# A change to a kernel

A Trainium2 kernel in raw Bass. Each change is traced through the code before it is run; then its result is given, and at the end why.

## The inputs

From the reference program:

~~~python
D_MODEL = 2048
BATCH = 1
SEQ = 256
DEPTH = 1
CHUNK = 64
N_META = 16
CONV_WIDTH = D_MODEL // 2
CONV_GROUPS = 8
CONV_KERNEL = 31
HEAD_DIM = 128
N_DELTA_HEADS = (D_MODEL // 2) // HEAD_DIM
DELTA_WIDTH = N_DELTA_HEADS * HEAD_DIM
SHORT_CONV = 4
MIX_WIDTH = CONV_WIDTH + DELTA_WIDTH
N_GROUPS = 4
EXPERTS_PER_GROUP = 8
N_EXPERTS = N_GROUPS * EXPERTS_PER_GROUP
TOP_K = 2
D_EXPERT = 512
EPS = 1e-6
IN_COLS = 2 * CONV_WIDTH + 4 * DELTA_WIDTH + 2 * N_DELTA_HEADS
kernel_name = 'hybrid_conformer_deltanet_hmoe'
_drawn_inputs = setup_inputs
def setup_inputs(seed: int = 0) -> dict:
    key = jax.random.key(seed)
    ks = jax.random.split(key, 24)
    f32 = jnp.float32
    def nrm(k, shape, scale):
        return jax.random.normal(k, shape, f32) * scale
    dt = jnp.exp(jax.random.uniform(ks[9], (DEPTH, N_DELTA_HEADS), f32, math.log(1e-3), math.log(1e-1)))
    return {
        'x': nrm(ks[0], (BATCH, SEQ, D_MODEL), 1.0),
        'meta': nrm(ks[1], (N_META, D_MODEL), 1.0),
        'attn_norm': 1.0 + nrm(ks[2], (DEPTH, D_MODEL), 0.02),
        'w_in': nrm(ks[3], (DEPTH, D_MODEL, IN_COLS), D_MODEL ** -0.5),
        'conv_dw_w': nrm(ks[4], (DEPTH, CONV_KERNEL, CONV_WIDTH), CONV_KERNEL ** -0.5),
        'conv_dw_b': nrm(ks[5], (DEPTH, CONV_WIDTH), 0.02),
        'conv_ln_g': 1.0 + nrm(ks[6], (DEPTH, CONV_WIDTH), 0.02),
        'conv_ln_b': nrm(ks[7], (DEPTH, CONV_WIDTH), 0.02),
        'short_conv_w': nrm(ks[8], (DEPTH, SHORT_CONV, 3 * DELTA_WIDTH), SHORT_CONV ** -0.5),
        'a_log': jnp.log(jax.random.uniform(ks[10], (DEPTH, N_DELTA_HEADS), f32, 1.0, 16.0)),
        'dt_bias': dt + jnp.log(-jnp.expm1(-dt)),
        'delta_norm_g': 1.0 + nrm(ks[11], (DEPTH, HEAD_DIM), 0.02),
        'w_out': nrm(ks[12], (DEPTH, MIX_WIDTH, D_MODEL), MIX_WIDTH ** -0.5),
        'ffn_norm': 1.0 + nrm(ks[13], (DEPTH, D_MODEL), 0.02),
        'w_group': nrm(ks[14], (DEPTH, D_MODEL, N_GROUPS), D_MODEL ** -0.5),
        'b_group': nrm(ks[15], (DEPTH, N_GROUPS), 0.01),
        'w_router': nrm(ks[16], (DEPTH, D_MODEL, N_EXPERTS), D_MODEL ** -0.5),
        'b_router': nrm(ks[17], (DEPTH, N_EXPERTS), 0.01),
        'w_gate': nrm(ks[18], (DEPTH, N_EXPERTS, D_MODEL, D_EXPERT), D_MODEL ** -0.5),
        'w_up': nrm(ks[19], (DEPTH, N_EXPERTS, D_MODEL, D_EXPERT), D_MODEL ** -0.5),
        'w_down': nrm(ks[20], (DEPTH, N_EXPERTS, D_EXPERT, D_MODEL), D_EXPERT ** -0.5),
        'final_norm': 1.0 + nrm(ks[21], (D_MODEL,), 0.02),
    }
def setup_inputs(seed=0):
    import zlib
    import numpy as np
    out = dict(_drawn_inputs(seed))
    spreads = {}
    factors = {'attn_norm': 3.403,
     'conv_ln_g': 12.531,
     'conv_ln_b': 24.536,
     'delta_norm_g': 3.714,
     'ffn_norm': 2.875,
     'b_group': 177.141,
     'b_router': 5.294,
     'final_norm': 21.144,
     'conv_dw_b': 3.368}
    for name, (base, spread) in spreads.items():
        noise = np.random.default_rng([zlib.crc32(name.encode()), seed]).standard_normal(out[name].shape)
        drawn = base * np.exp(spread * noise) if base else spread * noise
        out[name] = jnp.asarray(drawn.astype(out[name].dtype))
    for name, factor in factors.items():
        out[name] = (out[name] * factor).astype(out[name].dtype)
    return out
~~~

## The kernel

This version passes the check below. Parts that the changes do not touch are left out, as marked.

~~~python
from contextlib import ExitStack
import concourse.bass as bass
import numpy as np
from concourse import mybir
F32 = mybir.dt.float32
I32 = mybir.dt.int32
U32 = mybir.dt.uint32
ALU = mybir.AluOpType
ACT = mybir.ActivationFunctionType
AX = mybir.AxisListType.X
P = 128
D = 2048
KD = D // P
META = 16
SEQ = 256
TT = SEQ // P
T = META + SEQ
# ... lines 18 to 29 left out
EPS = 1e-6
# ... lines 31 to 43 left out
def shape_constants():
# ... lines 45 to 56 left out
    for n, b in enumerate(LEVELS):
# ... lines 58 to 61 left out
def delta_events(engine, c):
# ... lines 63 to 67 left out
    if engine == "dve":
        return ["turn", "decay"] + (["att"] if c else []) + ["lvl0", "rhs"] + [h[1] for h in halves] + ["apply"] + \
            (["scale", "back"] if c else [])
# ... lines 71 to 89 left out
def tile_order():
    tiles, b = [], 0
    while b < len(BLOCKS):
        kind, first = BLOCKS[b]
        if kind == "b":
            tiles += [(k, first + j, b + i, j) for two in ((0, 1), (2, 3)) for i, k in enumerate("ba") for j in two]
# ... lines 96 to 103 left out
TILES = tile_order()
LAST_C = [max(n for n, tl in enumerate(TILES) if tl[0] == "c" and tl[1] % 8 // 4 == hh) for hh in range(2)]
LAST_V = [max(n for n, tl in enumerate(TILES) if tl[0] == "c" and tl[1] // 4 == 4 + hh) for hh in range(2)]
C_ORDER = [tl[1] for tl in TILES if tl[0] == "c"]
TILES_THROUGH = [1 + max(n for n, tl in enumerate(TILES) if tl[2] == b) for b in range(len(BLOCKS))]
# ... lines 109 to 113 left out
N_FIRST, N_ROWS, N_LATER = 2, 8, 10
PAUSE_AFTER = [{"turn": 1}] + [{"turn": 1, "decay": 1, "a1": 1, "apply": 1}] * 2
def step_slots():
    slots = [False] * (4 * len(TILES))
# ... lines 118 to 122 left out
                slots[q] = True
            q += 1 + PAUSE_AFTER[c].get(event, 0)
    return [slots[i:i + 4] for i in range(0, len(slots), 4)]
STEP_SLOTS = step_slots()
FIRST_STEP = LAST_V[0] + 2
def unused(kind, channel):
# ... lines 129 to 135 stand in the diff
DOWN_BANKS, LAST_DOWN_BANKS = (3, 4), (5, 6)
TAPS_BEFORE = 11
TAPS_BETWEEN = 2
def hybrid_kernel(nc, x, meta, attn_norm, w_in, conv_dw_w, conv_dw_b, conv_ln_g, conv_ln_b, short_conv_w,
                  a_log, dt_bias, delta_norm_g, w_out, ffn_norm, w_group, b_group, w_router, b_router,
                  w_gate, w_up, w_down, final_norm, cst_in, masks_in, out):
    with ExitStack() as ctx:
        def sb(name, cols, dt=F32):
            return ctx.enter_context(nc.sbuf_tensor(name, [P, cols], dt))
        def sem(name):
            return ctx.enter_context(nc.semaphore(name))
        ring = sb("ring", SLOTS * SLOT)
        region_h = sb("region_h", 4096)
        region_u = sb("region_u", KD * T)
        region_qy = sb("region_qy", QKV * (T + 3) + 8 * (HISTORY + T))
        region_s = sb("region_s", 1536)
        region_m = sb("region_m", 4096 + 4 * T + BANK)
# ... lines 153 to 156 left out
        w_ba = sb("w_ba", KD * 16 + 16)
        w_rt = sb("w_rt", KD * 36 + CAP - 36)
        g_ffn_pm = sb("g_ffn_pm", KD)
# ... lines 160 to 162 left out
        small = sb("small", 416)
        rounds_i = sb("rounds_i", 2, I32)
        idx_u = sb("idx_u", 32, U32)
        banks = [ctx.enter_context(nc.psum_tensor(f"bank{i}", [P, BANK], F32))[:, :] for i in range(8)]
        slot = [ring[:, SLOT * s:SLOT * (s + 1)] for s in range(SLOTS)]
        region_q, region_y = region_qy[:, 0:QKV * (T + 3)], region_qy[:, QKV * (T + 3):]
        gate_e, conv_acc = region_m[:, 4096:4096 + 2 * T], region_m[:, 4096 + 2 * T:4096 + 4 * T]
        lmask1 = region_m[:, 4096 + 4 * T:]
        big = [ring[:, BIG * i:BIG * (i + 1)] for i in range(6)] + [region_qy[:, BIG * i:BIG * (i + 1)] for i in range(2)]
        half_a, half_b, down_w = [big[0:2], big[4:6]], big[2:4], big[6:8]
        ident, upper, lower = cst[:, C_ID:C_ID + P], cst[:, C_UP:C_UP + P], cst[:, C_LOW:C_LOW + P]
        supper, ones = cst[:, C_SUP:C_SUP + P], cst[:, C_ONE:C_ONE + P]
        mask3 = masks[:, :].rearrange("p (l n) -> p l n", n=P)
        g_attn, g_ffn, g_delta = cols[:, 0:16], cols[:, 16:32], cols[:, 32:33]
        short_w = cols[:, 57:153].rearrange("p (j c) -> p j c", c=QKV)
# ... lines 178 to 185 stand in the diff
        glu = region_y.rearrange("p (c t) -> p c t", t=HISTORY + T)
        mixT = region_m[:, 0:4096].rearrange("p (c t) -> p c t", t=SEQ)
        def temp(n, base=region_h):
            return base[:, BANK * n:BANK * (n + 1)].rearrange("p (h n) -> p h n", h=4)
        k_tok, r_tok, scratch, decay, att, ug, x_inv, y_inv = (temp(n) for n in range(8))
# ... lines 191 to 194 left out
        h_res = region_h[:, :].rearrange("p (t n) -> p t n", t=TT)
        un = region_u[:, 0:4096].rearrange("p (t n) -> p t n", t=TT)
# ... lines 197 to 199 left out
        baT = region_s[:, 0:T]
# ... lines 201 to 203 left out
        logits_tok = [banks[2][:, SEQ + 36 * t:SEQ + 36 * (t + 1)] for t in range(TT)]
# ... lines 205 to 211 left out
        sel_g = region_m[:, 0:256].rearrange("p (t n) -> p t n", t=TT)
        sel_w = region_m[:, 256:512].rearrange("p (t n) -> p t n", t=TT)
        sel_wT = region_m[:, 512:768]
        fin_b = half_a[1][0][:, 0:D]
        junk2 = region_m[:, 768:2816]
        ssq = small[:, 0:3]
        rstd = small[:, 3:6]
        ba_tok = small[:, 8:56].rearrange("p (c n) -> p c n", c=3)
        beta = small[:, 56:80].rearrange("p (c n) -> p c n", c=3)
        gdec = small[:, 80:104].rearrange("p (c n) -> p c n", c=3)
        ta = small[:, 104:128].rearrange("p (c n) -> p c n", c=3)
        tb = small[:, 128:152].rearrange("p (c n) -> p c n", c=3)
        ea = small[:, 152:160]
        egs = small[:, 160:232].rearrange("p (c n) -> p c n", c=3)
        kk, rk, qq, rq = (small[:, 232 + 4 * i:236 + 4 * i] for i in range(4))
# ... lines 227 to 232 stand in the diff
        gi = small[:, 104:120].rearrange("p (t n) -> p t n", t=TT)
        gneg = small[:, 128:136].rearrange("p (t n) -> p t n", t=TT)
        gex = small[:, 136:144].rearrange("p (t n) -> p t n", t=TT)
        pg = small[:, 144:146]
        ngm = small[:, 146:148]
        es = small[:, 148:212].rearrange("p (t n) -> p t n", t=TT)
        ev = small[:, 212:228].rearrange("p (t n) -> p t n", t=TT)
        ei = small[:, 228:244].rearrange("p (t n) -> p t n", t=TT)
        dv = small[:, 244:246]
        ex = small[:, 246:248]
        w1 = small[:, 248:250]
        w2 = small[:, 250:252]
        oh1 = small[:, 252:316].rearrange("p (t n) -> p t n", t=TT)
        oh2 = small[:, 316:380].rearrange("p (t n) -> p t n", t=TT)
        cmx = small[:, 380:381]
        rnd = small[:, 381:384]
        ssh = small[:, 384:386]
        rsh = small[:, 386:388]
        idx3 = idx_u[:, :].rearrange("p (a t n) -> p a t n", a=2, t=TT)
        rank3 = masks[:, 0:TT * NE].rearrange("p (t n) -> p t n", t=TT)
        comb3 = masks[:, TT * NE:2 * TT * NE].rearrange("p (t n) -> p t n", t=TT)
        slot_full = [sem(f"slot_full{s}") for s in range(SLOTS)]
        slot_free = [sem(f"slot_free{s}") for s in range(SLOTS)]
        x_loaded0 = sem("x_loaded0")
        x_loaded1 = sem("x_loaded1")
        meta_loaded = sem("meta_loaded")
        first_loaded = sem("first_loaded")
# ... lines 260 to 265 left out
        rstd_ready = sem("rstd_ready")
# ... lines 267 to 269 left out
        b_full = sem("b_full")
        d_full = [[sem(f"d_full{x_}{i}") for i in range(2)] for x_ in range(2)]
        first_quarter = sem("first_quarter")
        b_half_free = sem("b_half_free")
        b_half_full = sem("b_half_full")
        a2_full = sem("a2_full")
# ... lines 276 to 283 stand in the diff
        ut_act = sem("ut_act")
        cols_turned = sem("cols_turned")
        cols_ready = sem("cols_ready")
        ba_done = sem("ba_done")
        ba_copied = sem("ba_copied")
        ba_turned = sem("ba_turned")
# ... lines 290 to 343 left out
        order_dve = sem("order_dve")
        order_act = sem("order_act")
        fin_act = sem("fin_act")
        fin_dve = sem("fin_dve")
        class Order:
            def __init__(self, eng, s):
                self.eng, self.s, self.n, self.base = eng, s, 0, 0
            def then(self, ins):
                ins.then_inc(self.s, 1)
                self.n += 1
                return ins
            def settle(self):
                self.eng.wait_ge(self.s, self.base + self.n)
        def b4(ap, n=P):
            return ap.unsqueeze(2).to_broadcast([ap.shape[0], 4, n])
        def m4(ap):
            return ap.unsqueeze(1).to_broadcast([ap.shape[0], 4, ap.shape[1]])
        bk = [b_[:, :].rearrange("p (h n) -> p h n", h=4) for b_ in banks]
        lnh = small[:, 388:389]
# ... lines 363 to 379 left out
        def _(sp):
            sp.dma_start(x_in[:, 0, :], x_v[:, 0, :]).then_inc(x_loaded0, 16)
            sp.dma_start(x_in[:, 1, :], x_v[:, 1, :]).then_inc(x_loaded1, 16)
# ... lines 383 to 452 left out
            def load_b_in_halves(u):
                for h in range(2):
# ... lines 455 to 458 left out
                    for v, view in enumerate((gate_v, up_v)):
                        sp.dma_start(half_b[v][:, 2048 * h:2048 * (h + 1)], view[u, 1][:, 2048 * h:2048 * (h + 1)]
                                     ).then_inc((b_half_full, b_full)[h], 16)
            def load_d(e, ahead, u):
                if isinstance(u, int) and u + ahead == 0:
                    sp.wait_ge(out_done, 4 * TT)
# ... lines 465 to 468 left out
            def load_last_d(u):
                sp.wait_ge(a_free, u + 1)
                sp.dma_start(half_a[0][1], down_v[NE - 1, 1]).then_inc(d_full[1][1], 16)
                for f, full in enumerate((d_full[1][0], last_quarter_full)):
# ... lines 473 to 489 left out
            for h in range(2):
                sp.wait_ge(first_quarter, h + 1)
                for v, view in enumerate((gate_v, up_v)):
# ... lines 493 to 495 left out
            for v, view in enumerate((gate_v, up_v)):
# ... lines 497 to 521 left out
            for n, i in enumerate(STORE_ORDER):
                if i in SCALED_BY_ACT:
                    sp.wait_ge(fin_scaled, SCALED_BY_ACT.index(i) + 1)
                else:
                    sp.wait_ge(fin_dve, [j for j in STORE_ORDER if j not in SCALED_BY_ACT].index(i) + 1)
                sp.dma_start(out_v[:, i // 4, column(i)], un[:, i // 4, column(i)]).then_inc(out_stored, 16)
            sp.wait_ge(out_stored, 16 * 4 * TT)
        @block.tensor
        def _(pe):
            mm, tr = nc.tensor.matmul, nc.tensor.transpose
            pe.wait_ge(warm_zeroed, 1)
            for _ in range(WARM):
# ... lines 534 to 552 stand in the diff
                tr(banks[7][:, 0:57], rows[0:57, 0:P], ident[0:57, 0:57])
                for i, (n, at) in enumerate(((96, 57), (124, 153), (124, 277))):
                    last = tr(banks[7][:, at:at + n], rows[0:n, P * (i + 1):P * (i + 2)], ident[0:n, 0:n])
                last.then_inc(cols_turned, 1)
            def gate_products():
                pe.wait_ge(later_loaded, 16 * N_LATER)
                pe.wait_ge(zeroed, 4)
                for k in range(KD):
                    side = 32 * (k % 4)
                    last = mm(banks[4][side:side + 32, 0:T], w_ba[:, 16 * k:16 * k + 32], uT[:, k, :],
                              start=k < 4, stop=k >= KD - 4)
                last.then_inc(ba_done, 1)
            def gate_turns():
                pe.wait_ge(ba_copied, 1)
                for c, (t0, m) in enumerate(CHUNKS):
                    last = mm(banks[5][0:m, 16 * c:16 * (c + 1)], baT[:, t0:t0 + m], fold4, start=True, stop=True)
                last.then_inc(ba_turned, 1)
            def decay_sums():
                pe.wait_ge(gate_dve, 6)
                for c, (t0, m) in enumerate(CHUNKS):
# ... lines 573 to 576 left out
                last.then_inc(gsum_done, 1)
            def project(n, b, j, width):
                if n >= 2:
                    pe.wait_ge((tile_read0, tile_read1)[n % 2], n // 2)
                for g in range(4):
                    s = 4 * (b % 3) + g
# ... lines 583 to 589 stand in the diff
                    for k in range(4):
                        last = mm(banks[n % 2][:, 0:width], slot[s][:, 512 * k + P * j:512 * k + P * (j + 1)],
                                  uT[:, 4 * g + k, T - width:T], start=g == k == 0, stop=g == k == 3)
                    if g == 3:
                        last.then_inc(tile_done, 1)
                    elif j == 3:
                        last.then_inc(slot_free[s], 1)
                    yield
            def delta():
                pe.wait_ge(gexp_ready, 9)
                prev = None
                for g in GROUPS:
# ... lines 602 to 609 left out
                    for j, h in heads:
                        tr(bk[2][0:m, j, :], k_(h), ident)
                        tr(bk[3][0:m, j, :], v_(h), ident)
                        if c:
                            tr(bk[4][0:m, j, :], q_(h), ident)
# ... lines 615 to 628 left out
                    for j, h in heads:
                        last = tr(bk[3][0:m, j, 0:m], lmask[0][0:m, j, 0:m], ident[0:m, 0:m])
# ... lines 631 to 637 left out
                    for v in range(1, n_levels(c)):
                        pe.wait_ge(delta_pool, POOL_AT[(g, f"mask{v}")])
                        pe.wait_ge(delta_dve, DVE_AT[(g, "lvl0" if v == 1 else f"b{v - 1}")])
                        for j, h in heads:
# ... lines 642 to 647 left out
                            else:
                                for b_, lo in zip(A_BANKS, HALVES):
# ... lines 650 to 654 left out
                        for j, h in heads:
# ... lines 656 to 663 left out
                            else:
                                for b_, lo in zip(Y_BANKS, HALVES):
                                    last = mm(bk[b_][lo, j, lo], x_inv[lo, j, lo], scratch[lo, j, lo], start=True, stop=True)
                                for b_, lo in zip(X_BANKS, HALVES[:1 if v == JOIN - 1 else 2]):
# ... lines 668 to 684 left out
                    if c:
                        pe.wait_ge(delta_dve, DVE_AT[(g, "scale")])
                        for j, h in heads:
                            last = tr(bk[3][:, j, :], o_tok[:, j, :], ident)
                        last.then_inc(delta_pe, 1)
# ... lines 690 to 700 stand in the diff
                if n == 2:
                    turn_rows()
                if n == 10:
                    gate_products()
                if n == 11:
# ... lines 706 to 708 left out
            for _ in steps:
                pass
            def project_out(t, chunks, quarters=range(4)):
                for n_k in chunks:
# ... lines 713 to 719 left out
                    for q in quarters:
                        last = mm(banks[4 * t + q], mixT[:, k, P * t:P * (t + 1)], w_slots[n_k][:, BANK * q:BANK * (q + 1)],
                                  start=n_k == 0, stop=n_k == KD - 1)
                        if n_k == KD - 1:
# ... lines 724 to 727 left out
            def router_turn(t, g):
# ... lines 729 to 732 left out
                for k in range(4):
                    last = tr(banks[g % 2][:, P * k:P * (k + 1)], h_res[:, t, P * (4 * g + k):P * (4 * g + k + 1)], ident)
                last.then_inc(un_turned, 1)
            def router_product(t, g):
# ... lines 737 to 742 left out
                for k in range(4):
                    n, side = 4 * g + k, CAP * (k % 2)
                    last = mm(banks[2][side:side + CAP, P * t:P * (t + 1)], w_rt[:, 36 * n:36 * n + CAP], uTf[g % 2][:, k, :],
                              start=n < 2, stop=n >= KD - 2)
# ... lines 747 to 758 left out
            for q, tile_read in enumerate((tile_read0, tile_read1)):
                pe.wait_ge(tile_read, len(TILES) // 2)
                for _ in project_out(0, range(4), (q,)):
                    pass
            pe.wait_ge(delta_dve, DVE_AT[(GROUPS[-1], "back")])
            for _ in project_out(0, range(4), (2, 3)):
                pass
# ... lines 766 to 768 left out
            for _ in project_out(0, range(4, SQUARES_AFTER)):
                pass
# ... lines 771 to 773 left out
            for _ in project_out(0, range(SQUARES_AFTER, KD)):
                pass
            pe.wait_ge(ln_act, 8)
            first_router = router_steps(0)
            for n_k, _ in enumerate(project_out(1, range(SLOTS))):
# ... lines 779 to 808 left out
            pe.wait_ge(h_ready, 4 * TT)
# ... lines 810 to 814 left out
            pe.wait_ge(route_dve, TT)
# ... lines 816 to 969 left out
        def _(act):
# ... lines 971 to 981 left out
            def rstd_of(i, m):
                own.then(act_fn(lnt[0:m, i:i + 1], ssq[0:m, i:i + 1], ACT.Ln, bias=EPS, scale=1.0 / D))
                own.settle()
                act_fn(rstd[0:m, i:i + 1], lnt[0:m, i:i + 1], ACT.Exp, scale=-0.5).then_inc(rstd_ready, 1)
            rows_of = ((ffn_norm, 16), (delta_norm_g, 32), (conv_dw_b, 33), (conv_ln_g, 41), (conv_ln_b, 49))
            act.dma_start(m_in, meta).then_inc(meta_loaded, 16)
            act.dma_start(ident, cst_in[:, 0:P]).then_inc(first_loaded, 16)
            act.dma_start(rows[0:16, 0:P], attn_norm[0].rearrange("(r n) -> r n", n=P)).then_inc(first_loaded, 16)
            for a, r in rows_of:
                act.dma_start(rows[r:r + a.shape[1] // P, 0:P], a[0].rearrange("(r n) -> r n", n=P)).then_inc(rows_loaded, 16)
            act.wait_ge(meta_loaded, 16)
# ... lines 993 to 1008 stand in the diff
                last.then_inc(ut_act, 1)
            def take_raw(n, i):
                act.wait_ge(tile_done, n + 1)
                if i == 0:
                    act.wait_ge(zeroed, 5)
                skip = unused("c", C_ORDER[i])
                act_fn(raw[:, C_ORDER[i], SHORT - 1 + skip:], banks[n % 2][:, 0:T - skip], ACT.Copy).then_inc(
                    (tile_read0, tile_read1)[n % 2], 1)
            def silu_raw(i):
                act.wait_ge(short_done, i + 1)
                t0 = META if C_ORDER[i] < NH else 0
                act_fn(raw[:, C_ORDER[i], SHORT - 1 + t0:], conv_acc[:, T * (i % 2) + t0:T * (i % 2 + 1)], ACT.Silu
                       ).then_inc(silu_done, 1)
            def gate_logits():
                ln_exp_table()
                act.wait_ge(gate_dve, 2)
                act_fn(tb[:, :, :], ta[:, :, :], ACT.Exp, scale=-1.0).then_inc(gate_act, 1)
                act_fn(beta[:, :, :], ba_tok[:, :, 0:NH], ACT.Exp, scale=-1.0).then_inc(gate_act, 1)
                act.wait_ge(later_loaded, 16 * N_LATER)
                act_fn(ea, alog_b[:, :], ACT.Exp).then_inc(gate_act, 1)
                act.wait_ge(gate_act, 1)
                act_fn(ta[:, :, :], tb[:, :, :], ACT.Ln, bias=1.0).then_inc(gate_act, 1)
            def decays():
                ln_exp_table()
                act.wait_ge(gsum_done, 1)
                for c, (_, m) in enumerate(CHUNKS):
                    for at, n_ in ((0, m), (8, m), (16, P)):
                        act_fn(egs[0:n_, c, at:at + 8], banks[6][0:n_, 24 * c + at:24 * c + at + 8], ACT.Exp
                               ).then_inc(gexp_ready, 1)
            def delta():
                for g in GROUPS:
# ... lines 1040 to 1042 left out
                    act_fn(k_tok[0:m], bk[2][0:m], ACT.Copy)
                    act_fn(r_tok[0:m], bk[3][0:m], ACT.Copy)
                    last = act_fn(scratch[0:m], bk[2][0:m], ACT.Square)
                    if c:
                        last = act_fn(x_inv[0:m], bk[4][0:m], ACT.Square)
# ... lines 1048 to 1051 left out
                    own.then(act_fn(lnt[0:m], kk[0:m], ACT.Ln, bias=EPS))
                    if c:
                        own.then(act_fn(lnq[0:m], qq[0:m], ACT.Ln, bias=EPS))
                    own.settle()
                    own.then(act_fn(rk[0:m], lnt[0:m], ACT.Exp, scale=-0.5))
                    if c:
                        own.then(act_fn(rq[0:m], lnq[0:m], ACT.Exp, scale=-0.5))
                        own.then(act_fn(rq2[0:m], lnq[0:m], ACT.Exp, scale=-1.0))
                    act.wait_ge(delta_pe, PE_AT[(g, "decay")])
                    act_fn(decay[0:m, :, 0:m], bk[6][0:m, :, 0:m], ACT.Exp).then_inc(delta_act, 1)
                    if c:
                        act_fn(att[0:m, :, 0:m], bk[7][0:m, :, 0:m], ACT.Exp).then_inc(delta_act, 1)
                    yield
                    yield
                    for v in range(1, n_levels(c)):
# ... lines 1067 to 1069 left out
                        if c == 0:
                            last = act_fn(scratch[0:m, :, 0:m], bk[3][0:m, :, 0:m], ACT.Copy)
                        elif v == JOIN:
                            last = act_fn(scratch[0:CAP, :, CAP:P], bk[3][0:CAP, :, CAP:P], ACT.Copy)
                        else:
                            for b_, lo in zip(A_BANKS, HALVES):
                                last = act_fn(scratch[lo, :, lo], bk[b_][lo, :, lo], ACT.Copy)
# ... lines 1077 to 1080 left out
                    act_fn(w_tok[0:m], bk[7][0:m], ACT.Copy).then_inc(delta_act, 1)
                    yield
                    if c:
                        ln_exp_table()
                        act.wait_ge(delta_dve, DVE_AT[(g, "apply")])
                        own.then(act_fn(lnt[0:m], oo[0:m], ACT.Ln, bias=EPS))
                        own.settle()
                        act_fn(ro[0:m], lnt[0:m], ACT.Exp, scale=-0.5).then_inc(delta_act, 1)
# ... lines 1089 to 1122 left out
            for i in range(4):
                act.wait_ge(ln_dve, i + 1)
                act_fn(ln_sq[i], mixT[:, 2 * i:2 * i + 2, :], ACT.Square).then_inc(ln_act, 1)
            for i in range(4):
                act.wait_ge(ln_pe, 5 + i)
                own.then(act_fn(ln_sq[i], banks[4 + i][:, :].rearrange("p (c n) -> p c n", c=2), ACT.Ln, bias=EPS,
                                scale=1.0 / P))
                own.settle()
                act_fn(ln_sq[i], ln_sq[i], ACT.Exp, scale=-0.5).then_inc(ln_act, 1)
# ... lines 1132 to 1136 left out
            for t in range(TT):
# ... lines 1138 to 1146 left out
                act_fn(rsh[:, t:t + 1], lnh, ACT.Exp, scale=-0.5).then_inc(h_rstd, 1)
                def normalise(g):
                    act_fn(un[:, t, BANK * g:BANK * (g + 1)].rearrange("p (k q) -> p k q", k=4),
                           h_res[:, t, :].rearrange("p (q k) -> p k q", k=KD)[:, 4 * g:4 * g + 4, :], ACT.Copy,
                           scale=rsh[:, t:t + 1]).then_inc(un_ready, 1)
                act.wait_ge(h_rstd, t + 1)
                act.wait_ge(logit_part, 4 * (t + 1))
                act_fn(lgT[:, P * t:P * (t + 1)], banks[2][:, P * t:P * (t + 1)], ACT.Copy).then_inc(logits_copied, 1)
# ... lines 1155 to 1157 left out
                act_fn(gex[:, t, :], g8[:, t, 0:NG], ACT.Exp, bias=ngm[:, t:t + 1], accum_out=pg[:, t:t + 1]
                       ).then_inc(route_act, 1)
                act.wait_ge(route_second, t + 1)
                act_fn(ex[:, t:t + 1], dv[:, t:t + 1], ACT.Exp).then_inc(route_act, 1)
# ... lines 1162 to 1166 left out
            def take_hidden(u, x_):
                act.wait_ge(hid_turned, u + 1)
                act_fn(hidT[:, x_], banks[2][:, 0:KF * CAP].rearrange("p (k n) -> p k n", k=KF), ACT.Copy
                       ).then_inc(hidt_ready, 1)
            def take_weights(p):
                act.wait_ge(selw_turned, p + 1)
                act_fn(sel_wT, banks[7][:, 0:SEQ], ACT.Copy).then_inc(selw_ready, 1)
            def take_y(u, x_, bank=DOWN_BANKS[1]):
                act.wait_ge(down_done, u + 1)
                for v in range(2):
                    c0 = 1024 * v + BANK
                    last = act_fn(ypair[CAP * x_:CAP * (x_ + 1), c0:c0 + BANK], banks[bank][CAP * v:CAP * (v + 1), :], ACT.Copy)
# ... lines 1179 to 1210 left out
            for t in range(TT):
                for q in range(4):
                    act.wait_ge(scatter_read, first_added + 4 * t + q)
                    v = column(q)
                    own.then(act_fn(junk2[:, v], h_res[:, t, v], ACT.Square, accum_out=ssp[:, q:q + 1]))
                own.settle()
                own.then(act_fn(ssq4, ssp, ACT.Copy, accum_out=ssh[:, t:t + 1]))
                own.settle()
                own.then(act_fn(lnh, ssh[:, t:t + 1], ACT.Ln, bias=EPS, scale=1.0 / D))
                own.settle()
                act_fn(rsh[:, t:t + 1], lnh, ACT.Exp, scale=-0.5).then_inc(fin_act, 1)
            act.wait_ge(fin_act, 2)
            for n, i in enumerate(SCALED_BY_ACT):
                act.wait_ge(fin_multiplied, n + 1)
                v = column(i)
                act_fn(un[:, 1, v], un[:, 1, v], ACT.Copy, scale=rsh[:, 1:2]).then_inc(fin_scaled, 1)
        @block.vector
        def _(dve):
            tt, ts, stt = dve.tensor_tensor, dve.tensor_scalar, dve.scalar_tensor_tensor
            own = Order(dve, order_dve)
# ... lines 1231 to 1262 stand in the diff
                dve.tensor_copy(cols[:, 57:153], banks[7][:, 57:153])
                dve.tensor_copy(cols[:, 153:401], banks[7][:, 153:401]).then_inc(cols_ready, 1)
                dve.wait_ge(cols_ready, 2)
            def gates():
                dve.wait_ge(ba_turned, 1)
                dve.wait_ge(zeroed, 5)
                dve.wait_ge(later_loaded, 16 * N_LATER)
                dve.tensor_copy(ba_tok[0:META, 0, :], banks[5][0:META, 0:16])
                step(dve.tensor_copy(ba_tok[:, 1:3, :], banks[5][:, 16:48].rearrange("p (c n) -> p c n", c=2)))
                dtb3 = dt_b[:, :].unsqueeze(1).to_broadcast([P, 3, NH])
                tt(tb[:, :, :], ba_tok[:, :, NH:], dtb3, ALU.add).then_inc(gate_dve, 1)
                dve.wait_ge(gate_dve, 1)
                stt(out=ta[:, :, :], in0=tb[:, :, :], scalar=-1.0, in1=tb[:, :, :], op0=ALU.mult, op1=ALU.max)
                ts(gdec[:, :, :], tb[:, :, :], 0.0, None, ALU.max).then_inc(gate_dve, 1)
                dve.wait_ge(gate_act, 4)
                tt(gdec[:, :, :], gdec[:, :, :], ta[:, :, :], ALU.add).then_inc(gate_dve, 1)
                dve.wait_ge(gate_dve, 3)
                stt(out=gdec[:, :, :], in0=gdec[:, :, :], scalar=-1.0, in1=ea.unsqueeze(1).to_broadcast([P, 3, NH]),
                    op0=ALU.mult, op1=ALU.mult).then_inc(gate_dve, 1)
                ts(beta[:, :, :], beta[:, :, :], 1.0, None, ALU.add).then_inc(gate_dve, 1)
                dve.wait_ge(gate_dve, 5)
                dve.reciprocal(beta[:, :, :], beta[:, :, :]).then_inc(gate_dve, 1)
            def short_conv(n, i):
                ch = C_ORDER[i]
                t0 = META if ch < NH else 0
                acc = conv_acc[:, T * (i % 2) + t0:T * (i % 2 + 1)]
# ... lines 1289 to 1291 left out
                step(ts(acc, raw[:, ch, t0:T], short_w[:, 0, ch:ch + 1], None, ALU.mult))
                for j in range(1, SHORT):
                    ins = stt(out=acc, in0=raw[:, ch, j + t0:j + T], scalar=short_w[:, j, ch:ch + 1], in1=acc,
                              op0=ALU.mult, op1=ALU.add)
                    if j < SHORT - 1:
                        step(ins)
                    else:
                        ins.then_inc(short_done, 1)
            def delta():
                dve.wait_ge(gexp_ready, 9)
                for g in GROUPS:
# ... lines 1303 to 1307 left out
                    tt(ug[0:m, :, 0:m], m4(upper[0:m, 0:m]), b4(gdec[0:m, c, hs4], m), ALU.mult)
                    dve.wait_ge(delta_act, ACT_AT[(g, "turn")])
                    last = dve.tensor_reduce(kk[0:m], scratch[0:m], AX, ALU.add)
                    if c:
                        last = dve.tensor_reduce(qq[0:m], x_inv[0:m], AX, ALU.add)
# ... lines 1313 to 1315 left out
                    own.then(tt(decay[0:m, :, 0:m], decay[0:m, :, 0:m], bk[5][0:m, :, 0:m], ALU.mult))
                    own.then(tt(coef_b[0:m], beta[0:m, c, hs4], rk[0:m], ALU.mult))
                    if c:
                        tt(coef_a[0:m], e_up, rk[0:m], ALU.mult)
                    own.settle()
                    step(tt(coef_s[0:m], coef_b[0:m], rk[0:m], ALU.mult))
                    tt(decay[0:m, :, 0:m], decay[0:m, :, 0:m], b4(coef_s[0:m], m), ALU.mult).then_inc(delta_dve, 1)
                    if c:
                        dve.wait_ge(delta_act, ACT_AT[(g, "att")])
                        tt(att[0:m, :, 0:m], att[0:m, :, 0:m], bk[2][0:m, :, 0:m], ALU.mult).then_inc(delta_dve, 1)
                    yield
                    dve.wait_ge(delta_pe, PE_AT[(g, "lvl0")])
                    tt(y_inv[0:m, :, 0:m], m4(ident[0:m, 0:m]), bk[3][0:m, :, 0:m], ALU.subtract)
                    tt(x_inv[0:m, :, 0:m], m4(ident[0:m, 0:m]), lmask[0][0:m, :, 0:m], ALU.subtract).then_inc(delta_dve, 1)
                    yield
                    if c:
                        step(tt(scratch[0:m], bk[5][0:m], b4(coef_a[0:m]), ALU.mult))
                        own.then(tt(r_tok[0:m], r_tok[0:m], scratch[0:m], ALU.subtract))
                        tt(o_tok[0:m], bk[2][0:m], b4(e_up), ALU.mult)
                        own.settle()
                    tt(r_tok[0:m], r_tok[0:m], b4(coef_b[0:m]), ALU.mult).then_inc(delta_dve, 1)
# ... lines 1337 to 1354 left out
                    if c:
# ... lines 1356 to 1361 left out
                        else:
                            dve.wait_ge(delta_pool, POOL_AT[(g, "fade")])
                            tt(state[:, hs4], state[:, hs4], bk[6], ALU.add).then_inc(delta_dve, 1)
                        dve.wait_ge(delta_act, ACT_AT[(g, "norm")])
                        step(stt(out=coef_o, in0=ro, scalar=HD ** -0.5, in1=rq, op0=ALU.mult, op1=ALU.mult))
                        tt(o_tok, o_tok, b4(coef_o), ALU.mult).then_inc(delta_dve, 1)
# ... lines 1368 to 1382 left out
            def conv():
                for j0 in range(0, 8, 2):
                    for tap in range(TAPS):
                        for j in (j0, j0 + 1):
# ... lines 1387 to 1390 left out
                            stt(out=acc, in0=glu[:, j, tap:tap + SEQ], scalar=dw_w[:, tap, j:j + 1],
                                in1=acc if tap else cols[:, 33 + j:34 + j].to_broadcast([P, SEQ]),
                                op0=ALU.mult, op1=ALU.add).then_inc(conv_tap, 1)
# ... lines 1394 to 1429 left out
            for n, (kind, j, _, _) in enumerate(TILES):
# ... lines 1431 to 1445 left out
                if n == 10:
                    dve.wait_ge(ba_done, 1)
                    dve.tensor_copy(baT, banks[4][:, 0:T]).then_inc(ba_copied, 1)
# ... lines 1449 to 1453 left out
            for i in range(4):
                pr = mixT[:, 2 * i:2 * i + 2, :]
                dve.wait_ge(ln_pe, i + 1)
                stt(out=pr, in0=banks[4 + i][:, :].rearrange("p (c n) -> p c n", c=2), scalar=-1.0 / P, in1=pr,
                    op0=ALU.mult, op1=ALU.add).then_inc(ln_dve, 1)
# ... lines 1459 to 1490 left out
            def exponents(t):
                ts(ngm[:, t:t + 1], gm8[:, t, 0:1], -1.0, None, ALU.mult).then_inc(route_first, 1)
                tt(dv[:, t:t + 1], ev[:, t, 1:2], ev[:, t, 0:1], ALU.subtract).then_inc(route_second, 1)
# ... lines 1494 to 1519 left out
            def add_out(t, q):
                dve.wait_ge(out_done, 4 * t + q + 1)
                v = h_res[:, t, BANK * q:BANK * (q + 1)]
                tt(v, v, banks[4 * t + q][:, :], ALU.add).then_inc(h_ready, 1)
            def take_turned(t, g):
# ... lines 1525 to 1528 left out
                tt(uTf[g % 2], bk[g % 2], b4(g_ffn[:, 4 * g:4 * g + 4]), ALU.mult).then_inc(utf_ready, 1)
# ... lines 1530 to 1575 left out
            def gated_hidden(u, x_):
# ... lines 1577 to 1579 left out
                tt(hid[CAP:P, :], hs[CAP:P, :], banks[x_][CAP:P, :], ALU.mult).then_inc(hid_ready, 1)
# ... lines 1581 to 1586 left out
            def add_block(i, sb):
                v = h_res[:, i // 4, column(i)]
                tt(v, v, banks[sb[i % len(sb)]][:, :], ALU.add).then_inc(scatter_read, 1)
# ... lines 1590 to 1645 left out
        def _(pool):
            pool.memset(region_h[:, 0:P + BANK], 0.0).then_inc(warm_zeroed, 1)
            pool.memset(glu[:, :, 0:HISTORY], 0.0).then_inc(zeroed, 1)
            pool.memset(ba_tok[:, :, :], 0.0).then_inc(zeroed, 1)
            pool.memset(w_rt[:, KD * 36:], 0.0).then_inc(zeroed, 1)
            pool.memset(w_ba[:, KD * 16:], 0.0).then_inc(zeroed, 1)
            pool.wait_ge(x_turned, 2 * 4 + 1)
# ... lines 1653 to 1712 left out
~~~

## The check

Each version is built for the chip and then run in the instruction-level simulator with its race detector on. The run must end, and the outputs must be finite and agree with the reference within bounds. A version can fail by a data race, a semaphore race, a deadlock, NaN or inf, wrong values, a read of memory that it has not written, or a refusal by the build. The simulator fills memory that was never written with NaN and refuses most reads of bytes that still belong to an earlier tile.

## Change 1, to the kernel above

~~~diff
--- before.py
+++ after.py
@@ -129,7 +129,11 @@
     return META - SHORT + 1 if kind == "c" and channel < NH else 0
 SQUARES_AFTER = 7
 WARM = 6
-UT_BY_DVE, UT_BY_ACT = (0, 1, 2, 4, 6), (3, 5, 7)
+UT_BY_DVE, UT_BY_ACT = (0, 1, 2, "meta", 4, 6), (3, 5, 7)
+def at_dve(i):
+    return UT_BY_DVE.index(i)
+def turned_at(i):
+    return 1 + i + (i >= 4)
 GATHER_FIRST = (5, 6, 4, 7)
 SCALED_BY_ACT, STORE_ORDER = (4, 5), (0, 1, 2, 3, 4, 6, 5, 7)
 SCATTER_BANKS, LAST_SCATTER_BANKS = (2, 7, 5, 6), (2, 7, 0, 1)
@@ -178,8 +182,6 @@
         dw_w = cols[:, 153:401].rearrange("p (j c) -> p j c", c=8)
         x_in = region_q[:, 0:4096].rearrange("p (t n) -> p t n", t=TT)
         m_in = region_m[0:META, 0:D]
-        diag_x = [region_h[:, 1024 + P * t:1024 + P * (t + 1)] for t in range(TT)]
-        diag_m = region_h[0:META, 1024 + P * TT:1024 + P * TT + META]
         junk = region_u[:, 0:D]
         uT = region_u[:, 0:KD * T].rearrange("p (k t) -> p k t", t=T)
         raw = region_q.rearrange("p (c t) -> p c t", t=T + 3)
@@ -227,6 +229,8 @@
         coef_s, coef_a, coef_b, coef_o = (small[:, 248 + 4 * i:252 + 4 * i] for i in range(4))
         oo, ro, rq2, lnt = (small[:, 264 + 4 * i:268 + 4 * i] for i in range(4))
         lnq = small[:, 280:284]
+        half_ssq = small[:, 280:282]
+        half_bias = small[:, 282:284]
         logit = small[:, 0:72].rearrange("p (t n) -> p t n", t=TT)
         g8 = small[:, 72:88].rearrange("p (t n) -> p t n", t=TT)
         gm8 = small[:, 88:104].rearrange("p (t n) -> p t n", t=TT)
@@ -276,8 +280,10 @@
         fin_scaled = sem("fin_scaled")
         fin_multiplied = sem("fin_multiplied")
         logit_part = sem("logit_part")
-        diag_ready = sem("diag_ready")
+        x_normed = sem("x_normed")
         x_squared = sem("x_squared")
+        m_normed = sem("m_normed")
+        x_half_normed = sem("x_half_normed")
         warm_zeroed = sem("warm_zeroed")
         x_turned = sem("x_turned")
         ut_dve = sem("ut_dve")
@@ -534,19 +540,25 @@
                 mm(banks[7], region_h[:, 0:P], region_h[:, P:P + BANK], start=True, stop=True)
             pe.wait_ge(first_loaded, 16 * N_FIRST)
             tr(banks[7][:, 0:16], rows[0:16, 0:P], ident[0:16, 0:16]).then_inc(cols_turned, 1)
-            pe.wait_ge(diag_ready, 1)
-            for k in range(KD):
-                last = mm(banks[1][:, META * k:META * (k + 1)], m_in[:, P * k:P * (k + 1)], diag_m, start=True, stop=True)
-            last.then_inc(x_turned, 1)
+            def warm(n):
+                for _ in range(n):
+                    mm(banks[7][:, 256:], region_h[:, 0:P], region_h[:, P:P + 256], start=True, stop=True)
             for i in range(2 * 4):
                 t, g = i // 4, i % 4
-                if g == 0:
-                    pe.wait_ge(diag_ready, 2 + t)
+                if i == 4:
+                    pe.wait_ge(m_normed, 1)
+                    for k in range(KD):
+                        last = tr(banks[1][:, META * k:META * (k + 1)], m_in[:, P * k:P * (k + 1)], ident[0:META, 0:META])
+                    last.then_inc(x_turned, 1)
+                    warm(2)
+                if g < 2:
+                    pe.wait_ge(x_normed, 1 + t)
+                else:
+                    pe.wait_ge(x_half_normed, 1 + t)
                 if i >= 5:
-                    pe.wait_ge(ut_dve, 2 + UT_BY_DVE.index(i - 5))
+                    pe.wait_ge(ut_dve, 1 + at_dve(i - 5))
                 for k in range(4):
-                    last = mm(bk[2 + i % 5][:, k, :], x_in[:, t, P * (4 * g + k):P * (4 * g + k + 1)], diag_x[t],
-                              start=True, stop=True)
+                    last = tr(bk[2 + i % 5][:, k, :], x_in[:, t, P * (4 * g + k):P * (4 * g + k + 1)], ident)
                 last.then_inc(x_turned, 1)
             def turn_rows():
                 pe.wait_ge(rows_loaded, 16 * N_ROWS)
@@ -583,7 +595,7 @@
                     if n == 0:
                         for i in (g, 4 + g):
                             if i in UT_BY_DVE:
-                                pe.wait_ge(ut_dve, 2 + UT_BY_DVE.index(i))
+                                pe.wait_ge(ut_dve, max(1 + at_dve(i), 1 + at_dve("meta")))
                             else:
                                 pe.wait_ge(ut_act, 1 + UT_BY_ACT.index(i))
                     pe.wait_ge(slot_full[s], 16 * loads_through(b))
@@ -690,11 +702,7 @@
                         yield
                     prev = g
             steps = delta()
-            for _ in zip(*(project(n, TILES[n][2], TILES[n][3], T) for n in range(2))):
-                pass
             for n, (kind, ch, b, j) in enumerate(TILES):
-                if n < 2:
-                    continue
                 for quarter, _ in enumerate(project(n, b, j, SEQ if kind == "z" else T - unused(kind, ch))):
                     if STEP_SLOTS[n][quarter]:
                         next(steps, None)
@@ -993,16 +1001,22 @@
             own.then(act_fn(region_h[0:META, D:], m_in, ACT.Square, accum_out=ssq[0:META, 0:1]))
             own.settle()
             rstd_of(0, META)
-            act.wait_ge(x_squared, 1)
-            rstd_of(1, P)
-            act.wait_ge(x_loaded1, 16)
-            own.then(act_fn(region_h[:, D:], x_in[:, 1, :], ACT.Square, accum_out=ssq[:, 2:3]))
-            own.settle()
-            rstd_of(2, P)
+            act.wait_ge(rstd_ready, 1)
+            act_fn(m_in, m_in, ACT.Copy, scale=rstd[0:META, 0:1]).then_inc(m_normed, 1)
+            for t, loaded in enumerate((x_loaded0, x_loaded1)):
+                act.wait_ge(loaded, 16)
+                own.then(act_fn(region_h[:, D:D + D // 2], x_in[:, t, 0:D // 2], ACT.Square, accum_out=ssq[:, t + 1:t + 2]))
+                own.settle()
+                act.wait_ge(x_squared, t + 1)
+                own.then(act_fn(lnt[:, t + 1:t + 2], ssq[:, t + 1:t + 2], ACT.Ln, bias=half_bias[:, t:t + 1], scale=1.0 / D))
+                own.settle()
+                act_fn(rstd[:, t + 1:t + 2], lnt[:, t + 1:t + 2], ACT.Exp, scale=-0.5).then_inc(rstd_ready, 1)
+                act.wait_ge(rstd_ready, 2 + t)
+                act_fn(x_in[:, t, D // 2:], x_in[:, t, D // 2:], ACT.Copy, scale=rstd[:, t + 1:t + 2]).then_inc(x_half_normed, 1)
             act.wait_ge(cols_ready, 1)
             for i in UT_BY_ACT:
                 t, g = i // 4, i % 4
-                act.wait_ge(x_turned, 2 + i)
+                act.wait_ge(x_turned, turned_at(i))
                 for k in range(4):
                     last = act_fn(uT[:, 4 * g + k, META + P * t:META + P * (t + 1)], bk[2 + i % 5][:, k, :], ACT.Copy,
                                   scale=g_attn[:, 4 * g + k:4 * g + k + 1])
@@ -1231,32 +1245,36 @@
             def step(ins):
                 own.then(ins)
                 own.settle()
-            dve.wait_ge(x_loaded0, 16)
-            stt(out=junk, in0=x_in[:, 0, :], scalar=1.0, in1=x_in[:, 0, :], op0=ALU.mult, op1=ALU.mult,
-                accum_out=ssq[:, 1:2]).then_inc(x_squared, 1)
-            def take_rstd(n, diag, m):
-                dve.wait_ge(rstd_ready, n + 1)
-                ts(diag, ident[0:m, 0:m], rstd[0:m, n:n + 1], None, ALU.mult).then_inc(diag_ready, 1)
-            dve.wait_ge(first_loaded, 16 * N_FIRST)
-            dve.wait_ge(warm_zeroed, 1)
-            take_rstd(0, diag_m, META)
-            take_rstd(1, diag_x[0], P)
+            def square_half(t):
+                dve.wait_ge((x_loaded0, x_loaded1)[t], 16)
+                v = x_in[:, t, D // 2:]
+                step(stt(out=region_h[:, D + D // 2:], in0=v, scalar=1.0, in1=v, op0=ALU.mult, op1=ALU.mult,
+                         accum_out=half_ssq[:, t:t + 1]))
+                ts(half_bias[:, t:t + 1], half_ssq[:, t:t + 1], 1.0 / D, EPS, ALU.mult, ALU.add).then_inc(x_squared, 1)
+            def normalise_half(t):
+                dve.wait_ge(rstd_ready, 2 + t)
+                v = x_in[:, t, 0:D // 2]
+                ts(v, v, rstd[:, t + 1:t + 2], None, ALU.mult).then_inc(x_normed, 1)
+            def take_x(i):
+                t, g = i // 4, i % 4
+                dve.wait_ge(x_turned, turned_at(i))
+                tt(uT[:, 4 * g:4 * g + 4, META + P * t:META + P * (t + 1)], bk[2 + i % 5], b4(g_attn[:, 4 * g:4 * g + 4]), ALU.mult
+                   ).then_inc(ut_dve, 1)
+            square_half(0)
+            normalise_half(0)
             dve.wait_ge(cols_turned, 1)
             dve.tensor_copy(cols[:, 0:16], banks[7][:, 0:16]).then_inc(cols_ready, 1)
-            def take_x(i):
-                t, g = i // 4, i % 4
-                dve.wait_ge(x_turned, 2 + i)
-                tt(uT[:, 4 * g:4 * g + 4, META + P * t:META + P * (t + 1)], bk[2 + i % 5], b4(g_attn[:, 4 * g:4 * g + 4]), ALU.mult
-                   ).then_inc(ut_dve, 1)
             dve.wait_ge(cols_ready, 1)
-            dve.wait_ge(x_turned, 1)
+            square_half(1)
+            take_x(0)
+            take_x(1)
+            normalise_half(1)
+            take_x(2)
+            dve.wait_ge(x_turned, 5)
             tt(uT[:, :, 0:META], banks[1][:, 0:KD * META].rearrange("p (k n) -> p k n", n=META),
                g_attn.unsqueeze(2).to_broadcast([P, KD, META]), ALU.mult).then_inc(ut_dve, 1)
-            take_x(0)
-            take_x(1)
-            take_rstd(2, diag_x[1], P)
-            for i in UT_BY_DVE[2:]:
-                take_x(i)
+            take_x(4)
+            take_x(6)
             def take_rows():
                 dve.wait_ge(cols_turned, 2)
                 dve.tensor_copy(cols[:, 16:57], banks[7][:, 16:57])
~~~

### Trace

1. The hunks, in order.
- Constants: `UT_BY_DVE` gains `"meta"`; `at_dve` and `turned_at` are new.
- Views: `diag_x` and `diag_m` (in `region_h` from column 1024) are removed.
- `half_ssq` = `small[:, 280:282]` and `half_bias` = `small[:, 282:284]` are added over `lnq`.
- Semaphores: `diag_ready` goes; `x_normed`, `m_normed` and `x_half_normed` arrive.
- PE start: transposes with `ident` replace the diagonal matmuls, the meta turn moves to `i == 4` (bank 1), and `warm(2)` writes `banks[7][:, 256:]`.
- PE `project`: new `ut_dve` targets. The interleaving of tiles 0 and 1 goes.
- ACT: `m_in` is scaled in place. Each x tile has its first half squared into `region_h[:, 2048:3072]` and its second half scaled in place.
- DVE: `square_half` writes `region_h[:, 3072:4096]`, `normalise_half` scales the first half, and the meta columns are now taken after `take_x(2)`.

2. `x_turned` counts. PE increments after i = 0, 1, 2, 3 (values 1 to 4), after meta (5), then after i = 4 to 7 (6 to 9). `turned_at(0)` = 1, `turned_at(3)` = 4, `turned_at(4)` = 6 and `turned_at(7)` = 9. DVE waits for 5 before the meta columns. The total of 9 equals Pool's `2 * 4 + 1`. The counts agree.

3. `ut_dve` counts. DVE takes 0, 1, 2, meta, 4, 6, giving values 1 to 6. PE at i = 5 rewrites bank 2 and waits for 1; i = 6 rewrites bank 3 and waits for 2; i = 7 rewrites bank 4 and waits for 3. Those are the reads of i = 0, 1 and 2. In `project` at n = 0, g = 0, i = 0 waits for max(1, 4) = 4, so meta is included, and i = 4 waits for 5. At g = 2, i = 6 waits for 6. Bank 1, which held meta, is next written by tile 1, after the wait for 4. This closes.

4. Could the PE wait and the DVE wait form a cycle? DVE runs `square_half(0)`, then waits for `rstd_ready` 2. ACT reaches that after meta, after its own first-half square and after `x_squared` 1, which DVE has given. DVE then waits for `cols_turned`, which PE gives before any x turn. `square_half(1)` comes before `take_x(0)` and needs only `x_loaded1`. ACT's loop for t = 1 needs `x_squared` 2, given there. PE at i = 4 needs `x_normed` 2, given after `take_x(1)`, whose turn is already done. No cycle.

5. Is x scaled in place before the other engine has read it? DVE squares columns 1024:2048 and then increments `x_squared`; ACT scales those columns after `act.wait_ge(x_squared, t + 1)`. ACT squares columns 0:1024 and settles before making rstd; DVE scales them after `rstd_ready` 2 + t. PE reads g < 2 after `x_normed` and g >= 2 after `x_half_normed`. For meta, ACT scales `m_in` after `rstd_ready` 1 and PE waits for `m_normed` 1. All halves are ordered.

6. The bias and operands. `half_ssq` is written by `step(stt(...))`, which settles; `half_bias` = half_ssq / D + EPS is then written, and ACT reads it after `x_squared`. With scale 1/D this gives (first + second) / D + EPS, the right quantity. The overlap with `lnq` matters only in `delta`, later on ACT after its last bias read. The meta transpose takes 16 by 128 against `ident[0:16, 0:16]` into 128 by 16, which fits.

7. The scratch destinations in `region_h`. The unchanged meta line is `act_fn(region_h[0:META, D:], m_in, ACT.Square, accum_out=...)`. With D = 2048 it writes partitions 0 to 15, columns 2048 to 4095. The first DVE work is `square_half(0)`, whose output is `region_h[:, D + D // 2:]`, partitions 0 to 127, columns 3072 to 4095. They share partitions 0 to 15, columns 3072 to 4095. Before the change, DVE's square went to `junk` in `region_u`, apart from ACT's.

8. Does anything order those two writes? ACT's is preceded by `act.wait_ge(meta_loaded, 16)`. DVE's is preceded only by `dve.wait_ge((x_loaded0, x_loaded1)[t], 16)`. The loads are separate DMAs, from the ACT queue and the SP queue, and neither waits on the other engine's square. DVE's first wait on anything ACT produces is `rstd_ready` 2 in `normalise_half(0)`, after the write. ACT's first wait on DVE is `x_squared` 1, after the meta square. The architecture page of the Trainium skill says that engines run in parallel and order themselves only through semaphores. So this is an unordered write against write on every schedule. The bytes are discarded, so values would not show it, but the race detector concerns accesses.

9. The other scratch writes. ACT's first-half square at 2048:3072 follows its own meta square, with a settle between, and does not touch DVE's columns. `square_half(1)` comes after `rstd_ready` 2, hence after the meta square. PE's warm reads end at column 640, clear of both. Only the first DVE square is exposed.

10. Bank 7. PE puts `tr(banks[7][:, 0:16], ...)` there and DVE copies it after `cols_turned` 1. At `i == 4`, `warm(2)` writes `banks[7][:, 256:]`. PE has by then waited on `x_normed` 1, `x_half_normed` 1 and `m_normed` 1. DVE gives `x_normed` 1 before its copy of bank 7, and no `ut_dve` wait comes before i = 5. So the DVE read and the PE write of bank 7 have no order, though their columns differ. The PSUM page of the Trainium skill says that a collision goes by bank and quadrant, not by address. In time the four turns probably come later than a 16-column copy, so this one is possible rather than certain to coincide.

11. Later uses. `turn_rows` rewrites `banks[7][:, 0:57]` at n = 2, after PE has seen `ut_dve` of at least 4, which follows the copy. The first tiles' widths now come from `unused`; `BLOCKS` is left out, so their kinds cannot be confirmed, and nothing rests on it.

12. Weighing. The counts, waits and arithmetic close. The first fault met is the unordered overlap of ACT's meta square and DVE's first half square in `region_h[0:16, 3072:4096]`, present on every schedule. The bank 7 access ranks second and belongs to the same class. The forecast is a data race.

Verdict before the run: it fails with a data race (chance of passing: 6 in 100).

### Result

The version failed with a data race.

~~~text
RaceCondition: Single-core race (core 0)
WRITE(region_h) without proper synchronization with prior op WRITE(region_h) which is DVE instruction #1, but this WRITE is only synchronized with DVE instructions through #0.
Prior Instruction I-5130 : DVE TensorScalarPtr wait:S[x_loaded0]>=16 out=[dt.float32@region_h_set+3072:[[4096, 128], [1, 1024]], dt.float32@small_set+280:[[416, 128], [1, 1]]] in=[dt.float32@region_qy_set+1024:[[8888, 128], [1, 1024]], 1, dt.float32@region_qy_set+1024:[[8888, 128], [1, 1024]]] op0=AluOpType.mult reverse0=False op1=AluOpType.mult reverse1=False apply_transpose=False is_tensor_scalar_addr=False is_scalar_tensor_tensor=True is_tensor_tensor_scan=False negate_second_output=False  update:S[order_dve]++1
Current Instruction I-4394 : ACT Activation wait:S[meta_loaded]>=16 out=[dt.float32@region_h_set+2048:[[4096, 16], [1, 2048]], dt.float32@small_set:[[416, 16], [1, 1]]] in=[dt.float32@region_m_set:[[5696, 16], [1, 2048]], 0, 1, 0] func=ActivationFunctionType.Square  update:S[order_act]++1
~~~

## Trying a fix

Steps 7 and 8 found it: DVE I-5130 writes `region_h` from 3072, ACT I-4394 partitions 0 to 15 from 2048. The repair gives DVE's squares separate scratch, `junk`, as before the change. Step 10's bank 7 gap gets a PE wait on `cols_ready`.

~~~diff
--- before.py
+++ after.py
@@ -551,4 +551,5 @@
                         last = tr(banks[1][:, META * k:META * (k + 1)], m_in[:, P * k:P * (k + 1)], ident[0:META, 0:META])
                     last.then_inc(x_turned, 1)
+                    pe.wait_ge(cols_ready, 1)
                     warm(2)
                 if g < 2:
@@ -1249,5 +1250,5 @@
                 dve.wait_ge((x_loaded0, x_loaded1)[t], 16)
                 v = x_in[:, t, D // 2:]
-                step(stt(out=region_h[:, D + D // 2:], in0=v, scalar=1.0, in1=v, op0=ALU.mult, op1=ALU.mult,
+                step(stt(out=junk[:, 0:D // 2], in0=v, scalar=1.0, in1=v, op0=ALU.mult, op1=ALU.mult,
                          accum_out=half_ssq[:, t:t + 1]))
                 ts(half_bias[:, t:t + 1], half_ssq[:, t:t + 1], 1.0 / D, EPS, ALU.mult, ALU.add).then_inc(x_squared, 1)
~~~

At the start, ACT alone now squares into `region_h`. `junk` shares bytes with `uT`, but both DVE squares settle before `take_x(0)`, and ACT sees `x_squared` 2 before it writes `uT`. The `cols_ready` wait needs only the first `cols_turned`, which PE has already given, so it adds no cycle. The remaining risk is a second fault hidden by the first, perhaps in a left-out line or in the widths of tiles 0 and 1. A pass is likely. Chance of passing: 85 in 100.

The patched version passed the check.

The pass confirms that no race is left between the squares with `junk[:, 0:D // 2]` in place; the patched version was not run on a chip. This cures the fault and keeps the split squares. No run tested `pe.wait_ge(cols_ready, 1)` alone; it holds `warm(2)` behind DVE's copy. The sentence in the try that the wait "needs only the first `cols_turned`" is false: that copy also follows `normalise_half(0)`, which needs `rstd_ready` 2. Still no cycle, since PE has passed `x_normed` 1.

## Why change 1 failed

The rule, from the architecture page of the Trainium skill, is that only a semaphore orders two engines. Before the change the two squares needed no order: the meta line was the same, but DVE squared into `junk` in `region_u`. A chip would likely not be harmed by this pair: both square outputs are junk, the sums go to `ssq` and `half_ssq`, and no printed line reads the shared bytes before rewriting them.

The trace in hindsight. The forecast was right. Steps 7 and 8 decided it and hold: one gives the shared bytes, the other finds no wait in either direction. The counts of steps 2 and 3 recount: `x_turned` reaches 9, `ut_dve` 6. Step 10's second fault, `warm(2)` on bank 7 against DVE's copy of `banks[7][:, 0:16]`, is ordered in the patched version by `cols_ready`; no run shows it by itself. The passing run supports the waits of steps 4 and 5 in the simulator. Step 11 left the tile kinds open because `BLOCKS` is not printed, and rested nothing on them.

To carry over. When a change moves an engine's output into another buffer, even one that is discarded, compare its partitions and columns with every other engine's reads and writes there. Where they overlap, find the semaphore that orders them. Unread results do not exempt two writes from the race check.
